# A change to a kernel

A Trainium2 kernel in raw Bass. Each change is traced through the code before it is run; then its result is given, and at the end why.

## The inputs

From the reference program:

~~~python
D_MODEL = 2048
BATCH = 1
SEQ = 256
DEPTH = 1
HEAD_DIM = 128
N_MIX_HEADS = D_MODEL // HEAD_DIM
A_HEADS = N_MIX_HEADS // 4
B_HEADS = (N_MIX_HEADS - A_HEADS) // 2
C_HEADS = N_MIX_HEADS - A_HEADS - B_HEADS
A_DK = HEAD_DIM
A_DV = HEAD_DIM
A_W = A_HEADS * A_DK
B_W = B_HEADS * HEAD_DIM
C_W = C_HEADS * HEAD_DIM
MIX_W = A_W + B_W + C_W
IN_SPLITS = [A_W, A_W, A_W, A_W, B_W, B_W, B_W, B_HEADS, C_W, C_W, C_W]
IN_COLS = sum(IN_SPLITS)
A_CHUNK = 64
B_Q_BLOCK = 128
C_BLOCK = 256
C_TOPK = 3
C_Q_BLOCK = 64
D_FF = 5632
CONV_W = 3
PLE_DIM = 256
EPS = 1e-6
TINY = 1e-30
NEG = -1e30
MIX_WIDTH = D_MODEL
BLOCK = 128
SWA_HEADS = 16
SWA_KV_HEADS = 2
SWA_HEAD_DIM = 64
SWA_GROUP = SWA_HEADS // SWA_KV_HEADS
WINDOW = 128
REL_BUCKETS = 32
REL_MAX_DIST = 128
MLA_HEADS = 8
MLA_Q_RANK = 384
MLA_KV_RANK = 128
MLA_NOPE_DIM = 128
MLA_ROPE_DIM = 64
MLA_V_DIM = 128
MLA_QK_DIM = MLA_NOPE_DIM + MLA_ROPE_DIM
ROPE_THETA = 10000.0
D_FF_2 = 4 * D_MODEL
OFF_SWA_Q = 0
def setup_inputs(seed=0):
    out = dict(first_inputs(seed))
    for name, value in second_inputs(seed + 1).items():
        if name != "x":
            out[name + "_2"] = value
    return out
def setup_inputs(seed=0):
    import zlib
    import numpy as np
    out = dict(_drawn_inputs(seed))
    spreads = {}
    factors = {'attn_norm': 3.946,
     'fox_bf': 4.395,
     'hgrn_onorm': 8.0,
     'fox_qnorm': 8.0,
     'fox_knorm': 8.0,
     'moba_qnorm': 8.0,
     'moba_knorm': 8.0,
     'ffn_norm': 4.233,
     'conv_b': 8.0,
     'ple_norm': 64.0,
     'b_mod_2': 5.096,
     'attn_norm_g_2': 8.0,
     'swa_sinks_2': 200.0,
     'rel_bias_2': 12.301,
     'mla_q_norm_g_2': 31.587,
     'mla_kv_norm_g_2': 38.469,
     'mlp_norm_g_2': 22.836,
     'final_norm_g_2': 21.845}
    for name, (base, spread) in spreads.items():
        noise = np.random.default_rng([zlib.crc32(name.encode()), seed]).standard_normal(out[name].shape)
        drawn = base * np.exp(spread * noise) if base else spread * noise
        out[name] = __import__('jax').numpy.asarray(drawn.astype(out[name].dtype))
    for name, factor in factors.items():
        out[name] = (out[name] * factor).astype(out[name].dtype)
    return out
~~~

## The kernel

This version passes the check below. Parts that the changes do not touch are left out, as marked.

~~~python
from contextlib import ExitStack
import numpy as np
import concourse.bass as bass
from concourse import mybir
F32 = mybir.dt.float32
F32R = mybir.dt.float32r
ACT = mybir.ActivationFunctionType
ALU = mybir.AluOpType
AX = mybir.AxisListType
P = 128
T = 256
DM = 2048
# ... lines 13 to 17 left out
A_H, B_H, C_H = 4, 6, 6
# ... lines 19 to 31 left out
U_A, U_B, U_C = 16, 19, 18
# ... lines 33 to 39 left out
RAW = 4
HS = 4
LOOK = 3
# ... lines 43 to 52 left out
HROWS = 32 + 2 * B_H
def stages(*names):
    return {n: i + 1 for i, n in enumerate(names)}
class Counts:
    def __init__(self, eng, **start):
        self.eng, self.n, self.i, self.per = eng, dict(start), None, {}
    def val(self, name, value):
        step = self.per.get(name, 0)
        return value + self.i * step if step else value
    def loop(self, times, body, **per):
        before = dict(self.n)
# ... lines 64 to 84 left out
def build(nc, a):
    ctx = ExitStack()
    with ctx:
# ... lines 88 to 90 left out
        def sem(name):
            return ctx.enter_context(nc.semaphore(name))
        raw = at("raw", [P, RAW, 2048], 0)
        wh = at("wh", [P, HS, 1024], 32, F32R)
        wl = at("wl", [P, HS, 1024], 48, F32R)
# ... lines 96 to 114 left out
        ones = at("ones", [P, P], 181.5)
# ... lines 116 to 121 left out
        small = at("small", [P, 64], 187.125)
        stat = lambda J, n: small[:, 8 * (J % 3) + 2 * n:8 * (J % 3) + 2 * n + 2]
        strip = small[:, 40:40 + 4 * B_H - 1]
        fqt = small[:, 24:24 + 2 * B_H]
# ... lines 126 to 136 left out
        kk = at("kk", [P, A_H, T], T0)
        kq = at("kq", [P, A_H, T], T0 + 4)
# ... lines 139 to 165 left out
        rcol = small[:, 24:26]
# ... lines 167 to 172 left out
        PS = [ctx.enter_context(nc.psum_tensor(f"ps{i}", [P, 512], F32)) for i in range(8)]
        rel_dram = nc.dram_tensor("rel_rows", [SWA_H, 384], F32, kind="Internal").ap()
        c_dram = nc.dram_tensor("c_silu", [KB, P], F32, kind="Internal").ap()
        s_raw = [sem(f"raw_loaded{i}") for i in range(RAW)]
        s_round, s_split, s_used, s_evac = map(sem, ("hi_rounded", "lo_ready", "half_used", "block_taken"))
        s_modl = [sem(f"mod_loaded{i}") for i in range(MOD_SLOTS)]
        s_modu, s_mod = sem("mod_used"), sem("mod_ready")
        s_dch = sem("dve_chain")
        s_par, s_p, s_c, s_hm, s_cs, s_cact = map(sem, (
            "params_loaded", "p_loaded", "c_loaded", "hmask_loaded", "cossin_loaded", "c_exp_ready"))
        s_crow, s_cw, s_cb = map(sem, ("c_silu_ready", "c_silu_written", "c_spread"))
        s_x = [sem(f"x_loaded{g}") for g in range(4)]
# ... lines 185 to 190 stand in the diff
        s_sq, s_sqh, s_sqs, s_ssq, s_rms, s_yn, s_yh, s_xs = map(sem, (
            "squares_ready", "squares_halved", "squares_added", "square_sums", "rms_ready", "normed",
            "x_hi_ready", "x_pair_ready"))
        s_ha, s_hv, s_hp = map(sem, ("hgrn_act", "hgrn_dve", "hgrn_pe"))
        s_hsq, s_hss, s_hrms, s_hr, s_hb, s_hn, s_qk = map(sem, (
            "head_squares", "head_square_sums", "head_rms", "head_rstd", "head_rstd_spread",
            "head_normed", "qk_ready"))
        s_vT, s_vt, s_fa, s_fv = map(sem, ("v_transposed", "v_tokens", "gate_act", "gate_dve"))
        s_sc, s_lg, s_nm, s_ex, s_pr, s_tr, s_pt, s_pv, s_oe = map(sem, (
            "scores_ready", "scores_taken", "neg_max_ready", "exp_ready", "probs_ready",
            "probs_transposed", "probsT_copied", "pv_ready", "out_taken"))
        s_rl, s_rp, s_rr, s_rw, s_rb = map(sem, (
            "rel_loaded", "rel_rows_psum", "rel_rows_sbuf", "rel_rows_written", "bias_loaded"))
        s_pm, s_kvr = map(sem, ("rope_swapped", "rope_done"))
        s_conv, s_gel, s_hy, s_hh, s_h = map(sem, ("conv_ready", "gelu_ready", "h_ready", "h_hi_ready", "h_pair_ready"))
        s_ps, s_pled = map(sem, ("ple_sigmoid", "ple_added"))
        s_lsq, s_rcol, s_rrow, s_yx = map(sem, ("last_squares", "root_by_token", "root_spread", "x_weighted"))
        s_fin, s_out = map(sem, ("final_ready", "out_stored"))
# ... lines 209 to 212 left out
        GAIN = {**{n: cols(n) for n in ("attn", "ffn", "ple")}, "attn2": gmod[:, 0:KB], "mlp2": gmod[:, KB:2 * KB]}
        FIRST = {}
        u0 = b0 = 0
        for name, nu, nb in (("A", U_A, 16), ("B", U_B, 19), ("C", U_C, 18), ("out", U_OUT, 16), ("outb", U_OUT, 16),
# ... lines 217 to 227 left out
        N_ATTN, N_FFN, N_PLE, N_ATTN2, N_MLP2, N_FINAL = range(6)
        XS = {}
        n = 0
        for name, k in (("attn", 16), ("mix", 16), ("ffn", 16), ("p", 2), ("ple", 16), ("attn2", 16),
                        ("mix2", 16), ("mlp2", 16), ("mlp2n", 16)):
            XS[name] = n
            n += k
        RSTD = {n: rstd_a if n == N_ATTN else rstd_b if n == N_ATTN2 else rstd for n in range(6)}
        def gemm_blocks(kind, h):
            if kind == "full":
# ... lines 238 to 243 left out
        NBLK = {"full": 1, "eight": 2, "quad": 4}
        XPAIR = [xs[:, k, :, :] for k in range(KB)]
        XFFN = XPAIR[0:8] + [xc[:, k, :, :] for k in range(8)]
        XP = [px[:, k, :, :] for k in range(2)]
        XD = [xd[:, k, :, :] for k in range(KB)]
        XOF = {"attn": XPAIR, "ffn": XFFN, "ple": XPAIR, "attn2": XD, "mlp2": XD}
        XLAT = [xlat[:, k, :, :] for k in range(4)]
        XMIX = {"out": [xm[:, k, :, :] for k in range(KB // 2)] + XPAIR[8:16], "out2": XPAIR[8:16] + XPAIR[0:8]}
        SCALED = {"B": U_A, "C": U_A + U_B, "out": U_A + U_B + U_C,
                  "pleg": U_A + U_B + U_C + 2 * (D_FF // P)}
# ... lines 254 to 259 stand in the diff
        FOX_V, FOX_J, MOBA_N = 8, 13, 2 * U_C - 8
        MOBA_V = {30: 0, 34: 1}
        MIX_AT = 29
        MOBA_J = 1
        REL_AT, VT_AT, LAT, SWA_EARLY, SWA_J = 24, 8, 19, 6, 8
        MLA_J = 2
# ... lines 266 to 286 left out
        def fox_job(h):
            sel = ident[0:B_H, h:h + 1]
            return dict(scores=lambda t: [(sec[:, S0 + h, qt(t)], sec[:, S0 + B_H + h, 0:keys(t)]),
                                          (sel.to_broadcast([B_H, P]), fnp[:, 1, 0:keys(t)])],
                        bias=causal, scale=1.0, slope=None, sink=None, row=lambda t: fqt[:, B_H * t + h:B_H * t + h + 1],
                        v=[vt[:, q, h * P:(h + 1) * P] for q in range(2)], rows=slice(0, P), out=mix[:, A_H + h, :])
        def moba_job(h):
            return dict(scores=lambda t: [(sec[:, S1 + h, qt(t)], sec[:, S1 + C_H + h, 0:keys(t)])],
                        bias=dist, scale=None, slope=SLOPES[h], sink=None,
                        v=[vt[:, q, h * P:(h + 1) * P] for q in range(2)], rows=slice(0, P), out=mix[:, A_H + B_H + h, :])
# ... lines 297 to 317 left out
        @block.sync
        def _(sp):
            def load_x(g):
                sp.dma_start(x[:, 4 * g:4 * g + 4, :], a["x"][:, 4 * g:4 * g + 4, :]).then_inc(s_x[g], 16)
            sp.dma_start(par[:, :], a["par"]).then_inc(s_par, 16)
            load_x(0)
# ... lines 324 to 332 stand in the diff
            sp.dma_start(hmask[:, :, :], a["hmask"]).then_inc(s_hm, 16)
            rounds, rest = divmod(UNITS - RAW, RAW)
            with sp.Fori(0, rounds) as i:
                for r in range(RAW):
                    sp.wait_ge(s_split, i * (2 * RAW) + 2 * r + 2)
                    sp.dma_start(raw[:, r:r + 1, :],
                                 a["w"][bass.ds(i * RAW + (RAW + r), 1), :, :].rearrange("a p n -> p a n")
                                 ).then_inc(s_raw[r], 16)
            for r in range(rest):
                u = RAW * (rounds + 1) + r
                sp.wait_ge(s_split, 2 * (u - RAW) + 2)
                sp.dma_start(raw[:, r, :], a["w"][u, :, :]).then_inc(s_raw[r], 16)
            for q in range(4):
                sp.wait_ge(s_fin, q + 1)
                sp.dma_start(a["out"][:, 4 * q:4 * q + 4, :], y[:, 4 * q:4 * q + 4, :]).then_inc(s_out, 16)
            sp.wait_ge(s_out, 64)
        @block.gpsimd
        def _(pool):
            pool.dma_start(crow[:, :], a["c"]).then_inc(s_c, 16)
            pool.wait_ge(s_raw[1], 16)
# ... lines 353 to 368 left out
            pool.wait_ge(s_xs, XS["p"] + 2)
# ... lines 370 to 375 left out
            pool.wait_ge(s_used, 2 * FIRST["in2"][0])
# ... lines 377 to 385 left out
        def _(pe):
            c = Counts(pe, h=0, b=0, hp=0)
            def unit(kind, src, xwait=None, between=None, joined=False):
                for half in range(2):
                    if between:
                        between(half)
                    hh, b = c.n["h"], c.n["b"]
                    pe.wait_ge(s_split, c.val("h", hh + 1))
                    hi, lo = wh[:, hh % HS, :], wl[:, hh % HS, :]
                    for bi, tiles, first, last in gemm_blocks(kind, half):
                        if first and b + bi >= 4:
                            pe.wait_ge(s_evac, c.val("b", b + bi - 3))
                        out = PS[(b + bi) % 4]
                        for n, (t, k) in enumerate(tiles):
                            if xwait is not None and (half == 0 or kind == "full"):
                                pe.wait_ge(s_xs, xwait + k + 1)
                            w = slice(t * P, (t + 1) * P)
                            s, e = first and n == 0, last and n == len(tiles) - 1
                            xh, xl, pair = src[k][:, 0, :], src[k][:, 1, :], src[k].rearrange("p a t -> p (a t)")
                            if joined:
                                N = xh.shape[-1]
                                nc.tensor.matmul(out[:, 0:N], hi[:, w], xh, start=s, stop=False)
                                nc.tensor.matmul(out[:, 0:N], hi[:, w], xl, start=False, stop=False)
                                m = nc.tensor.matmul(out[:, 0:N], lo[:, w], xh, start=False, stop=e)
                            elif e and not s:
                                nc.tensor.matmul(out[:, 0:T], lo[:, w], xh, start=False, stop=False)
                                m = nc.tensor.matmul(out[:, :], hi[:, w], pair, start=False, stop=True)
                            else:
                                nc.tensor.matmul(out[:, :], hi[:, w], pair, start=s, stop=e)
                                m = nc.tensor.matmul(out[:, 0:T], lo[:, w], xh, start=False,
                                                     stop=e, skip_group_check=e)
                    m.then_inc(s_used, 1)
                    c.n["h"] += 1
                c.n["b"] += NBLK[kind]
            def square_sums(n, g):
                pe.wait_ge(s_sqs, 4 * n + g + 1)
                nc.tensor.matmul(PS[4][:, 0:T], ones[:, :], sqs[:, g, :], start=g == 0, stop=g == 3).then_inc(s_ssq, 1)
# ... lines 423 to 480 left out
            def level(lv):
                pe.wait_ge(s_hv, HV[f"kq{lv}"] if lv else HV["silu_q"])
                for t in range(2 if lv < 128 else 1):
                    for h in range(A_H):
# ... lines 485 to 488 left out
            def hgrn(i):
                k, r = divmod(i - H_LV, H_STEP)
                if i == H_V:
                    pe.wait_ge(s_const, 48)
                    pe.wait_ge(s_scl, 3 * A_H)
                    for t in range(2):
                        for h in range(A_H):
                            m = nc.tensor.transpose(PS[6 + t][:, h * P:(h + 1) * P], sec[:, S1 + 8 + h, qt(t)],
                                                    ident[:, :])
                    m.then_inc(s_hp, 1)
                if r == 0 and 0 <= k <= len(LEVELS):
                    level(([0] + LEVELS)[k])
                if i == H_END + 1:
                    pe.wait_ge(s_ha, HA["at01"])
                    for h in range(A_H):
                        o, q, hc = PS[6 + h // 2], (h % 2) * T, slice(h * P, (h + 1) * P)
                        nc.tensor.matmul(o[:, q:q + P], vtok[:, 0, hc], atd[:, 0, hc], start=True, stop=True)
                        nc.tensor.matmul(o[:, q + P:q + T], vtok[:, 0, hc], at01[:, hc], start=True, stop=False)
                        m = nc.tensor.matmul(o[:, q + P:q + T], vtok[:, 1, hc], atd[:, 1, hc], start=False, stop=True)
                    m.then_inc(s_hp, 1)
                if i == H_END + 2:
                    pe.wait_ge(s_ha, HA["sq"])
                    for h in range(A_H):
                        m = nc.tensor.matmul(PS[4][0:A_H, 0:T], into(h, A_H), kq[:, h, :], start=h == 0, stop=h == A_H - 1)
                    m.then_inc(s_hp, 1)
                if i == H_END + 3:
                    pe.wait_ge(s_hv, HV["rstd"])
                    for h in range(A_H):
# ... lines 517 to 528 stand in the diff
                head_norm(0, i)
                if 0 <= i - FOX_V < B_H // 2:
                    pe.wait_ge(s_scl, SCALED["C"])
                    v_transposes(0, sec[:, S0 + 2 * B_H:S0 + 3 * B_H, :], i - FOX_V)
                for j in fox_steps(i):
                    if j == 0:
# ... lines 535 to 555 left out
            for u in range(U_C):
                unit("full", XPAIR, between=lambda q: fox(2 * u + q))
# ... lines 558 to 566 left out
            def eights(name, src, between, n):
                for u in range(U_OUT):
                    unit("eight", src[0:8], XS[name] if u == 0 else None, lambda q: between(2 * u + q))
                for u in range(U_OUT):
                    unit("eight", src[8:16], XS[name] + 8 if u == 0 else None,
                         lambda q: early_sums(n, 2 * u + q, SUM_EIGHT))
            eights("mix", XMIX["out"], moba, N_FFN)
            def down(buf):
                c.n["hp"] += CH
                pe.wait_ge(s_h, c.val("hp", c.n["hp"]))
                for _ in range(KB // 2):
                    unit("eight", hpairs(buf))
            def ups(src, n=CH, name=None, late_sums=None, joined=False):
                for j in range(n):
                    unit("full", src, XS[name] if name and j == 0 else None, joined=joined)
                    if j == 1 and late_sums is not None:
                        square_sums(late_sums, 2)
                        square_sums(late_sums, 3)
# ... lines 585 to 593 left out
            pe.wait_ge(s_xs, XS["p"] + 2)
            for _ in range(2 * U_PLEP):
                hh, b = c.n["h"], c.n["b"]
                pe.wait_ge(s_split, hh + 1)
                for q in range(2):
                    pe.wait_ge(s_evac, b + q - 3)
                    for r in range(2):
                        out = PS[(b + q) % 4][:, r * T:(r + 1) * T]
                        for k in range(2):
                            w = slice((4 * q + 2 * r + k) * P, (4 * q + 2 * r + k + 1) * P)
                            hi, lo = wh[:, hh % HS, w], wl[:, hh % HS, w]
# ... lines 605 to 607 left out
                m.then_inc(s_used, 1)
# ... lines 609 to 623 left out
            def swa(i):
# ... lines 625 to 632 left out
                if i == LAT + 1:
# ... lines 634 to 638 left out
                    nc.tensor.matmul(PS[7][:, T:2 * T], ones[:, :], hsq4[:, 3, :], start=True, stop=True).then_inc(s_hss, 1)
# ... lines 640 to 651 left out
            for n in range(2 * (U_UQ + U_UKV)):
# ... lines 653 to 665 left out
                pe.wait_ge(s_split, hh + 1)
                src = XLAT[0:3] if n < 2 * U_UQ else XLAT[3:4]
                for q in range(nb):
                    pe.wait_ge(s_evac, b - 3 if nb == 1 else b - 2)
                    for r in range(2):
                        out = PS[(b + q) % 4][:, r * T:(r + 1) * T]
                        for k, pair in enumerate(src):
                            t = (2 * q + r) * len(src) + k
                            hi, lo = wh[:, hh % HS, t * P:(t + 1) * P], wl[:, hh % HS, t * P:(t + 1) * P]
                            nc.tensor.matmul(out, hi, pair[:, 0, :], start=k == 0, stop=False)
                            nc.tensor.matmul(out, hi, pair[:, 1, :], start=False, stop=False)
                            m = nc.tensor.matmul(out, lo, pair[:, 0, :], start=False, stop=k == len(src) - 1)
                m.then_inc(s_used, 1)
# ... lines 679 to 694 left out
            pe.wait_ge(s_xs, XS["mlp2n"] + KB)
            for _ in range(NC2 // 2 - 1):
                for q in range(2):
                    down(hs2[q])
                    ups(XPAIR)
# ... lines 700 to 702 left out
            def token_sums(src, first, last):
                for t in range(2):
                    m = nc.tensor.matmul(PS[4 + t][:, 0:1], src[:, qt(t)], ones[:, 0:1], start=first, stop=last)
                m.then_inc(s_ssq, 1)
            def final_sums(i):
                if i in SUM_EIGHT:
                    g = SUM_EIGHT.index(i)
                    pe.wait_ge(s_sqs, 4 * N_FINAL + g + 1)
                    token_sums(sqs[:, g, :], g == 0, False)
            for u in range(KB // 2):
                unit("eight", hpairs(hs2[1]), between=lambda q: final_sums(2 * u + q))
# ... lines 714 to 722 left out
            m.then_inc(s_rrow, 1)
        @block.scalar
        def _(act):
            c = Counts(act, h=0, b=0, t=0, g=0, y=0, k=0)
            def rnd(h):
                if h < 2 * UNITS:
# ... lines 729 to 736 stand in the diff
                    if h >= HS:
                        act.wait_ge(s_used, c.val("h", h - HS + 1))
                    nc.scalar.activation(wh[:, h % HS, :], raw[:, u % RAW, (h % 2) * 1024:(h % 2 + 1) * 1024],
                                         ACT.Copy).then_inc(s_round, 1)
            def step(after=None, between=None, first=None, late=None):
                for q in range(2):
                    if first and q == 0:
                        first()
                    rnd(c.n["h"] + LOOK)
                    c.n["h"] += 1
                    if after and q == 0:
                        after()
                    if late and q == 1:
                        late()
                    if between:
                        between(q)
            def half_copy(tmps):
                n = c.n["t"]
                act.wait_ge(s_used, c.val("h", c.n["h"]))
# ... lines 756 to 758 left out
                nc.scalar.activation(tmps[:, n % slots, :], PS[c.n["b"] % 4][:, T:2 * T], ACT.Copy).then_inc(s_hc, 1)
# ... lines 760 to 762 left out
            low_half_a = lambda: half_copy(tk_a)
            def steps(n):
                for _ in range(n):
                    step()
            def latent_take(n):
                b, q = FIRST["uq"][1] + sum(LATENT_BANKS[:n]), LATENT_BANKS[n] - 1
                act.wait_ge(s_used, c.n["h"])
                act.wait_ge(s_evac, b)
                nc.scalar.activation(LATENT_DST[n][q], PS[(b + q) % 4][:, :], ACT.Copy).then_inc(s_evac, 1)
            def squares(n, g):
                if 4 * n + g >= 2:
                    act.wait_ge(s_sqs, 4 * n + g - 1)
                nc.scalar.activation(sq[:, g % 2, :, :], x[:, 4 * g:4 * g + 4, :], ACT.Square).then_inc(s_sq, 1)
            def early_squares(n, i, first, every, ready):
                g, r = divmod(i - first, every)
                if r == 0 and 0 <= g < 3:
                    ready(g)
                    squares(n, g)
            def root_table():
                nc.scalar.activation(small[:, 36:37], col("eps"), ACT.Sqrt)
# ... lines 783 to 785 left out
            def hi_x(name, ks):
                for k in ks:
                    nc.scalar.activation(XOF[name][k][:, 0, 0:T], x[:, k, :], ACT.Copy, scale=GAIN[name][:, k:k + 1]
                                         ).then_inc(s_yh, 1)
            def shift_hi(n, shift):
                act.wait_ge(s_mod, n + 1)
                nc.scalar.activation(xd[:, :, 0, T:T + 2], shift.unsqueeze(2).to_broadcast([P, KB, 2]), ACT.Copy
# ... lines 793 to 798 left out
            def his(phase, dsts, srcs):
                act.wait_ge(s_used, 2 * FIRST[phase][0])
                for d, s in zip(dsts, srcs):
                    nc.scalar.activation(d[:, 0, :], s, ACT.Copy).then_inc(s_yh, 1)
# ... lines 803 to 816 left out
            def v_copy(n, g, bank=None):
                act.wait_ge(s_vT, n + g + 1)
                nc.scalar.activation(vt[:, :, 2 * g * P:(2 * g + 2) * P],
                                     PS[6 + g % 2 if bank is None else bank][:, :].rearrange("p (t c) -> p t c", t=2), ACT.Copy).then_inc(s_vt, 1)
            def job_step(j0, make, n, j):
                if 0 <= j - 3 < n:
                    d, J = make(j - 3), j0 + j - 3
                    act.wait_ge(s_pv, J + 1)
                    nc.scalar.activation(d["out"], PS[7][d["rows"], 0:T], ACT.Copy).then_inc(s_oe, 1)
                if 0 <= j - 2 < n:
# ... lines 827 to 830 left out
                    nc.scalar.activation(probT[:, J % 2, :], PS[6][:, 0:3 * P], ACT.Copy).then_inc(s_pt, 1)
                if j < n:
                    d, J = make(j), j0 + j
                    act.wait_ge(s_nm, J + 1)
                    for t in range(2):
                        p, top = prob[:, J % 3, part(t)], stat(J, 0)[:, t:t + 1]
                        m = nc.scalar.activation(p, p, ACT.Exp, bias=top, accum_out=stat(J, 1)[:, t:t + 1])
# ... lines 838 to 854 stand in the diff
                if i == 6:
                    root(N_ATTN)
            q4, f4, g4 = (sec[:, S1 + o:S1 + o + 4, :] for o in (0, 4, 12))
            def hgrn(i):
                k, r = divmod(i - H_LV, H_STEP)
                if i == H_EXP:
                    act.wait_ge(s_scl, A_H)
                    nc.scalar.activation(kq[:, :, :], f4, ACT.Exp, scale=-1.0).then_inc(s_ha, 1)
                    act.wait_ge(s_hv, HV["lb_d"])
                    nc.scalar.activation(small[:, 20:24], small[:, 16:20], ACT.Exp).then_inc(s_ha, 1)
                if i == H_LN:
                    act.wait_ge(s_hv, HV["ln_in"])
                    nc.scalar.activation(f4, f4, ACT.Ln)
                    nc.scalar.activation(kq[:, :, :], kq[:, :, :], ACT.Ln, scale=1.0 / LN_SPLIT).then_inc(s_ha, 1)
                if i == H_SIGQ:
                    act.wait_ge(s_hv, HV["w_free_q"])
                    act.wait_ge(s_scl, 2 * A_H)
                    nc.scalar.activation(kq[:, :, :], q4, ACT.Sigmoid).then_inc(s_ha, 1)
                if i == H_V + 1:
                    act.wait_ge(s_cw, 16)
                    act.wait_ge(s_hp, HP["vT"])
                    for t in range(2):
                        m = nc.scalar.activation(vtok[:, t, :], PS[6 + t][:, :], ACT.Copy)
                    m.then_inc(s_ha, 1)
                if i == H_GATE:
                    act.wait_ge(s_scl, U_A)
                    nc.scalar.activation(gsig[:, :, :], g4, ACT.Sigmoid).then_inc(s_ha, 1)
                if r == 1 and 0 <= k < len(LEVELS):
                    act.wait_ge(s_hv, HV[f"dec{LEVELS[k]}"])
                    nc.scalar.activation(kq[:, :, :], kq[:, :, :], ACT.Exp).then_inc(s_ha, 1)
                if i == H_END:
                    act.wait_ge(s_hp, HP["lvl128"])
                    nc.scalar.activation(at01[:, :], PS[4][:, :], ACT.Copy).then_inc(s_ha, 1)
                if i == H_END + 1:
                    act.wait_ge(s_hp, HP["o"])
                    for g in range(2):
                        m = nc.scalar.activation(kq[:, 2 * g:2 * g + 2, :].rearrange("p a t -> p (a t)"),
                                                 PS[6 + g][:, :], ACT.Square)
                    m.then_inc(s_ha, 1)
                if i == H_END + 2:
# ... lines 895 to 902 stand in the diff
                if i == 0:
                    act.wait_ge(s_hv, HV["done"])
                    act.wait_ge(s_scl, SCALED["C"])
                head_norm(0, S0, i)
                if 0 <= i - FOX_V < B_H // 2:
                    v_copy(0, i - FOX_V)
# ... lines 909 to 916 left out
                for j in fox_steps(i):
                    if j == 0:
                        act.wait_ge(s_fT, 1)
                        nc.scalar.activation(fqt, PS[7][:, 0:2 * B_H], ACT.Copy).then_inc(s_fq, 1)
# ... lines 921 to 929 left out
            for u in range(U_C):
                step(between=lambda q: fox(2 * u + q), first=low_half_a)
            def moba(i):
# ... lines 933 to 938 left out
                for h in out_taken(moba_steps, i):
                    act.wait_ge(s_oe, J_MOBA + h + 1)
                    his("out", XMIX["out"][A_H + B_H + h:], [mix[:, A_H + B_H + h, :]])
            low_half_a()
            def eights(phase, jobs_done, between, n, into_next, mixed, begin=None):
                for u in range(U_OUT):
                    step(between=lambda q: between(2 * u + q))
# ... lines 946 to 952 left out
                act.wait_ge(s_xs, XS[mixed] + 16)
                if begin:
                    begin()
                for u in range(U_OUT):
                    step(between=lambda q: second(2 * u + q))
# ... lines 958 to 960 left out
                squares(n, 3)
# ... lines 962 to 975 left out
            def h_hi(buf, j):
                c.n["y"] += 1
                act.wait_ge(s_hy, c.val("y", c.n["y"]))
                nc.scalar.activation(buf[:, j, 0, :], yf[:, (c.n["y"] - 1) % 2, :], ACT.Copy).then_inc(s_hh, 1)
# ... lines 980 to 994 left out
            def hi_p():
                act.wait_ge(s_p, 16)
                for k in range(2):
                    nc.scalar.activation(XP[k][:, 0, :], pin[:, k, :], ACT.Copy).then_inc(s_yh, 1)
# ... lines 999 to 1013 left out
            def proj_take(n):
                act.wait_ge(s_used, c.n["h"])
                act.wait_ge(s_evac, FIRST["plep"][1] + 2 * n)
                for q in range(2):
                    nc.scalar.activation(mix[:, 4 * n + 2 * q:4 * n + 2 * q + 2, :].rearrange("p a t -> p (a t)"),
                                         PS[(FIRST["plep"][1] + 2 * n + q) % 4][:, :], ACT.Copy).then_inc(s_evac, 1)
# ... lines 1020 to 1043 left out
            def shifted(j):
                if j == 1:
                    act.wait_ge(s_used, 2 * FIRST["pleg"][0])
# ... lines 1047 to 1050 left out
            def rel_rows(i):
                if i == REL_AT + 1:
                    act.wait_ge(s_rp, 1)
                    nc.scalar.activation(rrow[:, :], PS[5][0:SWA_H, 0:384], ACT.Copy).then_inc(s_rr, 1)
# ... lines 1055 to 1065 left out
            def swa(i):
                if i == VT_AT + 1:
                    act.wait_ge(s_vT, 7)
                    nc.scalar.activation(vt[:, 0, 0:T], PS[7][:, 0:T], ACT.Copy).then_inc(s_vt, 1)
# ... lines 1070 to 1077 left out
                for k in (0, 1, 2) if i == LAT + 5 else (3,) if i == LAT + 6 else ():
                    act.wait_ge(s_qk, 2 + k // 3)
                    nc.scalar.activation(XLAT[k][:, 0, :], sec2[:, CQ + k, :], ACT.Copy).then_inc(s_ch, 1)
# ... lines 1081 to 1134 left out
            def weighted(k):
# ... lines 1136 to 1140 left out
                nc.scalar.activation(y[:, k, :], x[:, k, :], ACT.Copy, scale=cols("final")[:, k:k + 1]).then_inc(s_yx, 1)
# ... lines 1142 to 1145 left out
            act.wait_ge(s_used, 2 * (UNITS - KB // 2))
# ... lines 1147 to 1155 left out
        def _(dve):
# ... lines 1157 to 1162 left out
            def sub(h):
                if h < 2 * UNITS:
                    dve.wait_ge(s_round, c.val("h", h + 1))
                    nc.vector.tensor_tensor(wl[:, h % HS, :], raw[:, (h // 2) % RAW, (h % 2) * 1024:(h % 2 + 1) * 1024],
                                            wh[:, h % HS, :].bitcast(F32), ALU.subtract).then_inc(s_split, 1)
            def half(before=None, after=None, pre=None):
                if pre:
                    pre()
                if before:
                    dve.wait_ge(s_used, c.val("h", c.n["h"]))
# ... lines 1173 to 1177 left out
            def tail(before):
                dve.wait_ge(s_used, c.val("h", c.n["h"]))
# ... lines 1180 to 1247 left out
            def lo_x(name, ks):
                for k in ks:
                    dve.wait_ge(s_yh, XS[name] + k + 1)
                    b = XOF[name][k]
                    nc.vector.scalar_tensor_tensor(b[:, 1, 0:T], x[:, k, :], GAIN[name][:, k:k + 1],
                                                   b[:, 0, 0:T].bitcast(F32), ALU.mult, ALU.subtract).then_inc(s_xs, 1)
# ... lines 1254 to 1261 left out
            def lo(ready, pair, src, shift=None):
                dve.wait_ge(s_yh, ready + 1)
                hi = pair[:, 0, :].bitcast(F32)
                if shift is None:
                    m = nc.vector.tensor_tensor(pair[:, 1, :], src, hi, ALU.subtract)
                else:
                    m = nc.vector.scalar_tensor_tensor(pair[:, 1, :], src, shift, hi, ALU.add, ALU.subtract)
                m.then_inc(s_xs, 1)
            def square_adds(n, g):
                q = g % 2
                dve.wait_ge(s_sq, 4 * n + g + 1)
                nc.vector.tensor_tensor(sq[:, q, 0:2, :], sq[:, q, 0:2, :], sq[:, q, 2:4, :], ALU.add).then_inc(s_sqh, 1)
                dve.wait_ge(s_sqh, 4 * n + g + 1)
                if n:
                    dve.wait_ge(s_ssq, 4 * n + g - 3)
                nc.vector.tensor_tensor(sqs[:, g, :], sq[:, q, 0, :], sq[:, q, 1, :], ALU.add).then_inc(s_sqs, 1)
            def early_adds(n, i, first, every):
                g, r = divmod(i - first, every)
                if r == 0 and 0 <= g < 3:
                    square_adds(n, g)
            def normed(ks):
                for k in ks:
                    if k >= 4:
                        dve.wait_ge(s_xs, XS["mlp2n"] + k - 3)
                    nc.vector.scalar_tensor_tensor(yn[:, k % 4, :], x[:, k, :], GAIN["mlp2"][:, k:k + 1], rstd[:, 0:T],
                                                   ALU.mult, ALU.mult).then_inc(s_yn, 1)
            def normed_lo(ks):
                for k in ks:
                    lo(XS["mlp2n"] + k, XPAIR[k], yn[:, k % 4, :], SH2[:, k:k + 1])
            def head_norm(m, s0, gq, gk, i):
                if i == 3:
# ... lines 1293 to 1295 left out
                    low = slice(32, HROWS)
                    nc.vector.tensor_tensor(hpair[low, :], hrs[low, :], hpair[low, :].bitcast(F32), ALU.subtract
# ... lines 1298 to 1304 left out
            def job_step(j0, make, n, j):
                if j < n:
# ... lines 1307 to 1310 left out
                    for t in range(2):
# ... lines 1312 to 1314 left out
                        elif d["slope"] is None:
# ... lines 1316 to 1333 left out
                    for t in range(2):
                        p = prob[:, J % 3, part(t)]
                        m = nc.vector.tensor_scalar(p, p, stat(J, 1)[:, t:t + 1], None, ALU.mult)
                    m.then_inc(s_pr, 1)
            nc.vector.memset(ones[:, :], 1.0).then_inc(s_ones, 1)
            link(nc.vector.memset(strip, 0.0))
# ... lines 1340 to 1355 stand in the diff
                    link(nc.vector.reciprocal(cexp[:, :], cexp[:, :]))
                    nc.vector.tensor_tensor(crow[:, :], crow[:, :], cexp[:, :], ALU.mult).then_inc(s_crow, 1)
                if i == 6:
                    rms_ready(N_ATTN)
            keep = lambda base: lambda j: take_scaled(sec[:, base + j, :], tk_a, rstd_a)
            A_DST = [4, 5, 6, 7, 0, 1, 2, 3, *range(8, 16)]
            q4, f4, i4, g4 = (sec[:, S1 + o:S1 + o + 4, :] for o in (0, 4, 8, 12))
            lbd, lbe, lbs, lbc, oml = (small[:, o:o + 4] for o in (16, 20, 24, 28, 32))
            def decays(k):
                lv, prev = LEVELS[k], ([0] + LEVELS)[k]
                b = cum if lv == 128 else f4
                n = A_H * T // (2 * lv)
# ... lines 1368 to 1374 left out
                mask = hmask[:, 0 if prev == 0 else 1 + LVL.index(prev), :].unsqueeze(1).to_broadcast([P, A_H, P])
                for t in range(2):
                    ps = PS[4 + t][:, :].rearrange("p (h s) -> p h s", h=A_H)
                    dst = atd[:, t, :].rearrange("p (h s) -> p h s", h=A_H)
# ... lines 1379 to 1388 left out
            def hgrn(i):
                k, r = divmod(i - H_LV, H_STEP)
# ... lines 1391 to 1399 left out
                if i in H_REC:
                    n = 2 * H_REC.index(i)
                    link(nc.vector.reciprocal(kq[:, n:n + 2, :], kq[:, n:n + 2, :]))
                if i == H_KEY:
                    link(*[nc.vector.scalar_tensor_tensor(kk[:, h, :], kk[:, h, :], oml[:, h:h + 1], kq[:, h, :],
                                                          ALU.mult, ALU.mult) for h in range(A_H)])
                    link(*[nc.vector.tensor_scalar(kq[:, h, :], kq[:, h, :], oml[:, h:h + 1], lbc[:, h:h + 1],
                                                   ALU.mult, ALU.add) for h in range(A_H)])
# ... lines 1408 to 1410 left out
                if i == H_SCAN:
# ... lines 1412 to 1414 left out
                    for h in range(A_H):
                        for t in range(2):
                            m = nc.vector.tensor_tensor_scan(cum[:, h, qt(t)], ones[:, :], f4[:, h, qt(t)], 0.0,
                                                             ALU.mult, ALU.add)
                    link(m)
                if i == H_SCAN + 1:
                    for h in range(A_H):
                        for t in range(4):
                            s = slice(64 * t, 64 * t + 64)
                            m = nc.vector.tensor_tensor_scan(f4[:, h, s], ones[:, 0:64], f4[:, h, s], 0.0,
# ... lines 1425 to 1443 left out
                if i == H_END + 2:
                    dve.wait_ge(s_hv, HV["silu_g"])
                    dve.wait_ge(s_ha, HA["rms"])
                    nc.vector.reciprocal(kk[0:A_H, 0, :], kk[0:A_H, 0, :]).then_inc(s_hv, 1)
# ... lines 1448 to 1538 left out
            def gates(n, first=None, lo_first=None, mod=lambda j: mods(1), rooted=None):
                def late():
                    rms_ready(rooted)
                    dve.wait_ge(s_used, c.n["h"])
# ... lines 1543 to 1562 left out
            def lo_p():
                for k in range(2):
                    dve.wait_ge(s_yh, XS["p"] + k + 1)
                    nc.vector.tensor_tensor(XP[k][:, 1, :], pin[:, k, :], XP[k][:, 0, :].bitcast(F32), ALU.subtract
                                            ).then_inc(s_xs, 1)
# ... lines 1568 to 1703 left out
            def mla(i):
                mods(i % 2)
                for h in out_taken(mla_steps, i - 1):
                    lo(XS["mix2"] + 8 + h, XMIX["out2"][8 + h], mix[:, 8 + h, :])
# ... lines 1708 to 1760 left out
def kernel(**inputs):
# ... lines 1762 to 1765 left out
    def feature_major(m):
        return np.ascontiguousarray(m.T.reshape(-1, P, m.shape[0]).transpose(1, 0, 2))
    def tiles(m):
        k, n = m.shape
        return m.reshape(k // P, P, n // P, P).transpose(2, 1, 0, 3)
    w = np.zeros((UNITS, P, 2, 8, P), f32)
    at = [0]
    def put(t, per_half):
        b, _, k, _ = t.shape
        if per_half == 0:
            w[at[0]:at[0] + b] = t.reshape(b, P, 2, 8, P)
            at[0] += b
        else:
            t = t.reshape(b // (2 * per_half), 2, per_half, P, k, P).transpose(0, 3, 1, 2, 4, 5)
# ... lines 1780 to 1789 stand in the diff
    put(tiles(w_in[:, o + B_H:o + B_H + 3 * c_w]), 0)
    for k in (0, KB // 2):
        put(tiles(i["w_out"][0])[:, :, k:k + KB // 2, :], 1)
    gate, up, down = (i[k][0] for k in ("w_gate", "w_up", "w_down"))
    n = CH * P
    for c in range(NC1 + 1):
# ... lines 1796 to 1811 left out
    uq = i["w_uq_2"][0].reshape(MLA_QR, MLA_H, MLA_N + MLA_R)
    put(tiles(np.concatenate([uq[:, :, MLA_N:].reshape(MLA_QR, -1), uq[:, :, :MLA_N].reshape(MLA_QR, -1)], axis=1)), 2)
    ukv = i["w_ukv_2"][0].reshape(MLA_KVR, MLA_H, MLA_N + HD)
    put(tiles(np.concatenate([ukv[:, :, MLA_N:].reshape(MLA_KVR, -1), ukv[:, :, :MLA_N].reshape(MLA_KVR, -1)], axis=1)), 4)
# ... lines 1816 to 1826 left out
    def param(name, v):
        o, k = COLS[name]
        par[:, o:o + k] = v.reshape(k, P).T
    for name, key in (("attn", "attn_norm"), ("ffn", "ffn_norm"), ("ple", "ple_norm"), ("attn2", "attn_norm_g_2"),
# ... lines 1831 to 1836 left out
    par[:, COLS["sink"][0]:COLS["sink"][0] + SWA_H] = i["swa_sinks_2"].reshape(-1)[order]
    taps = np.concatenate([i["conv_w"][0], i["conv_b"]], axis=0).reshape(4, -1, P)
    par[:, COLS["conv"][0]:] = taps.transpose(2, 1, 0).reshape(P, -1)
# ... lines 1840 to 1852 left out
    rel = np.concatenate([i["rel_bias_2"][:, order], np.full((1, SWA_H), NEG, f32)], axis=0)
# ... lines 1854 to 1878 left out
~~~

## The check

Each version is built for the chip and then run in the instruction-level simulator with its race detector on. The run must end, and the outputs must be finite and agree with the reference within bounds. A version can fail by a data race, a semaphore race, a deadlock, NaN or inf, wrong values, a read of memory that it has not written, or a refusal by the build. The simulator fills memory that was never written with NaN and refuses most reads of bytes that still belong to an earlier tile. The race detector takes semaphore waits and drains, with what follows from them, as order. Queue order serves between TensorE's matmuls and transposes, except in the row-tile case below; on another engine it does not order a compute instruction's write after an earlier compute instruction's read, whatever the distance. It also counts as data races, when nothing orders them, two engines on one PSUM bank and 32-partition quadrant, reads included; two matmuls from different row tiles of one tiling mode into one bank and quadrant; and two Pool instructions in which different Q7 cores both read or both write the same 16 partitions, the cores being counted from each operand's start partition. A wait on an engine's compute instruction covers its earlier compute instructions. Most reads of SBUF or PSUM bytes last written under another tensor's name are refused, padding included.

## Change 1, to the kernel above

~~~diff
--- before.py
+++ after.py
@@ -185,6 +185,7 @@
         s_w0, s_const = sem("first_half_loaded"), sem("constants_loaded")
         s_hc, s_scl, s_tap = sem("low_half_copied"), sem("block_scaled"), sem("last_tap_ready")
         s_ones = sem("ones_ready")
+        s_w2 = sem("third_half_loaded")
         s_pick, s_fT, s_fq = sem("selectors_ready"), sem("gate_sums_transposed"), sem("gate_sums_by_query")
         s_sh = sem("shift_split")
         s_ch, s_cl = sem("latent_hi_ready"), sem("latent_pair_ready")
@@ -254,6 +255,7 @@
         SCALED["in2"] = SCALED["pleg"] + U_PLEG
         SCALED["ffn2"] = SCALED["in2"] + U_IN2
         hpairs = lambda buf, n=CH: [buf[:, j, :, :] for j in range(n)]
+        FIRST_BLOCKS, ENTRY_SUMS = 4, (4, 6)
         MOD_UNIT = 5
         JOB_LAG = 3
         LEVELS = LVL + [128]
@@ -324,9 +326,11 @@
             sp.dma_start(raw[:, 0, 0:1024], a["w"][0, :, 0:1024]).then_inc(s_w0, 16)
             load_x(1)
             sp.dma_start(raw[:, 0, 1024:2048], a["w"][0, :, 1024:2048]).then_inc(s_raw[0], 16)
+            sp.dma_start(raw[:, 1, 0:1024], a["w"][1, :, 0:1024]).then_inc(s_w2, 16)
+            sp.dma_start(raw[:, 1, 1024:2048], a["w"][1, :, 1024:2048]).then_inc(s_raw[1], 16)
             load_x(2)
             load_x(3)
-            for u in range(1, RAW):
+            for u in range(2, RAW):
                 sp.dma_start(raw[:, u, :], a["w"][u, :, :]).then_inc(s_raw[u], 16)
             for dst, src in ((ident[:, :], a["ident"]), (dist[:, :], a["dist"]), (causal[:, :], a["causal"])):
                 sp.dma_start(dst, src).then_inc(s_const, 16)
@@ -517,12 +521,47 @@
                         m = nc.tensor.matmul(PS[4 + h // 2][:, (h % 2) * T:(h % 2 + 1) * T], spread(h, A_H),
                                              kk[0:A_H, 0, :], start=True, stop=True)
                     m.then_inc(s_hp, 1)
-            for u in range(U_A):
-                unit("full", XPAIR, XS["attn"] if u == 0 else None, lambda q: hgrn(2 * u + q))
-                if u in (1, 2):
-                    pe.wait_ge(s_ones, 2)
-                    square_sums(N_ATTN, 2 * u - 2)
-                    square_sums(N_ATTN, 2 * u - 1)
+            def first_blocks():
+                for h in range(2 * FIRST_BLOCKS):
+                    q, t = divmod(h, FIRST_BLOCKS)
+                    if h in ENTRY_SUMS:
+                        g = 2 * ENTRY_SUMS.index(h)
+                        square_sums(N_ATTN, g)
+                        square_sums(N_ATTN, g + 1)
+                    hi, lo = wh[:, h % HS, :], wl[:, h % HS, :]
+                    pe.wait_ge(s_round, h + 1)
+                    if h:
+                        pe.wait_ge(s_split, h + 1)
+                    for g in range(2):
+                        low = []
+                        for k in range(4 * g, 4 * g + 4):
+                            pair = XPAIR[8 * q + k]
+                            if t == 0:
+                                pe.wait_ge(s_xs, XS["attn"] + 8 * q + k + 1)
+                            last = q == 1 and k == 7
+                            high = lambda: nc.tensor.matmul(PS[t][:, :], hi[:, k * P:(k + 1) * P],
+                                                            pair.rearrange("p a t -> p (a t)"),
+                                                            start=q == 0 and k == 0, stop=last)
+                            if last:
+                                nc.tensor.matmul(PS[t][:, 0:T], lo[:, k * P:(k + 1) * P], pair[:, 0, :], start=False, stop=False)
+                                m = high()
+                                continue
+                            high()
+                            if h == 0:
+                                low.append(k)
+                            else:
+                                m = nc.tensor.matmul(PS[t][:, 0:T], lo[:, k * P:(k + 1) * P], pair[:, 0, :], start=False, stop=False)
+                        if h == 0:
+                            pe.wait_ge(s_split, 1)
+                        for k in low:
+                            m = nc.tensor.matmul(PS[t][:, 0:T], lo[:, k * P:(k + 1) * P], XPAIR[k][:, 0, :], start=False, stop=False)
+                    m.then_inc(s_used, 1)
+                    c.n["h"] += 1
+                c.n["b"] += FIRST_BLOCKS
+            pe.wait_ge(s_ones, 2)
+            first_blocks()
+            for u in range(FIRST_BLOCKS, U_A):
+                unit("full", XPAIR, between=lambda q: hgrn(2 * u + q))
             for u in range(U_A, U_A + U_B):
                 unit("full", XPAIR, between=lambda q: hgrn(2 * u + q))
             def fox(i):
@@ -729,8 +768,10 @@
                     u = h // 2
                     if h == 0:
                         act.wait_ge(s_w0, 16)
-                    elif h == 1:
-                        act.wait_ge(s_raw[0], 16)
+                    elif h == 2:
+                        act.wait_ge(s_w2, 16)
+                    elif h in (1, 3):
+                        act.wait_ge(s_raw[u], 16)
                     elif h % 2 == 0:
                         v = 16 * (u // RAW + 1)
                         act.wait_ge(s_raw[u % RAW], v + c.i * (c.per["h"] * 16 // (2 * RAW)) if c.per else v)
@@ -838,17 +879,23 @@
                         if d["sink"] is not None:
                             m = nc.scalar.activation(stat(J, 2)[:, t:t + 1], d["sink"], ACT.Exp, bias=top)
                     m.then_inc(s_ex, 1)
-            act.wait_ge(s_par, 16)
-            for g in range(4):
+            def entry_x(g):
                 act.wait_ge(s_x[g], 16)
                 hi_x("attn", range(4 * g, 4 * g + 4))
-                if g < LOOK:
-                    rnd(g)
-            squares(N_ATTN, 0)
-            squares(N_ATTN, 1)
+            act.wait_ge(s_ones, 1)
+            nc.scalar.activation(small[:, 36:37], ones[:, 0:1], ACT.Copy)
+            act.wait_ge(s_par, 16)
+            entry_x(0)
+            rnd(0)
+            entry_x(1)
+            rnd(1)
+            rnd(2)
+            entry_x(2)
             def entry(i):
-                if i < 2:
-                    squares(N_ATTN, 2 + i)
+                if i == 0:
+                    entry_x(3)
+                if i < 4:
+                    squares(N_ATTN, i)
                 if i == 2:
                     act.wait_ge(s_c, 16)
                     nc.scalar.activation(cexp[:, :], crow[:, :], ACT.Exp, scale=-1.0).then_inc(s_cact, 1)
@@ -895,8 +942,14 @@
                     act.wait_ge(s_hp, HP["var"])
                     nc.scalar.activation(kk[0:A_H, 0, :], PS[4][0:A_H, 0:T], ACT.Sqrt, scale=1.0 / HD,
                                          bias=col("eps")[0:A_H, :]).then_inc(s_ha, 1)
-            for u in range(U_A):
-                step(between=lambda q: (entry(2 * u + q), hgrn(2 * u + q)), first=low_half_a if u else None)
+            for i in range(2 * FIRST_BLOCKS):
+                if i > FIRST_BLOCKS:
+                    low_half_a()
+                rnd(c.n["h"] + LOOK)
+                c.n["h"] += 1
+                entry(i)
+            for u in range(FIRST_BLOCKS, U_A):
+                step(between=lambda q: hgrn(2 * u + q), first=low_half_a)
             for u in range(U_A, U_A + U_B):
                 step(between=lambda q: hgrn(2 * u + q), first=low_half_a)
             def fox(i):
@@ -1340,16 +1393,20 @@
             nc.vector.memset(into(0, 1), 1.0).then_inc(s_ones, 1)
             dve.wait_ge(s_ones, 2)
             dve.wait_ge(s_par, 16)
-            for g in range(4):
+            def entry_x(g):
                 dve.wait_ge(s_x[g], 16)
                 lo_x("attn", range(4 * g, 4 * g + 4))
-                if g < LOOK:
-                    sub(g)
+            entry_x(0)
+            sub(0)
+            entry_x(1)
+            sub(1)
+            sub(2)
+            entry_x(2)
             def entry(i):
-                if i < 3:
-                    square_adds(N_ATTN, i)
-                if i == 2:
-                    square_adds(N_ATTN, 3)
+                if i == 0:
+                    entry_x(3)
+                if 0 < i < 5:
+                    square_adds(N_ATTN, i - 1)
                 if i == 3:
                     dve.wait_ge(s_cact, 1)
                     link(nc.vector.tensor_scalar(cexp[:, :], cexp[:, :], 1.0, None, ALU.add))
@@ -1780,10 +1837,14 @@
             n = t.shape[0]
             w[at[0]:at[0] + n, :, :, 0:per_half * k] = t.reshape(n, P, 2, per_half * k, P)
             at[0] += n
+    def row_halves_apart(n):
+        t = w[0:n].transpose(2, 0, 1, 3, 4).copy()
+        w[0:n] = t.reshape(n, 2, P, 8, P).transpose(0, 2, 1, 3, 4)
     w_in = i["w_in"][0]
     a_w, b_w, c_w = A_H * HD, B_H * HD, C_H * HD
     o = 4 * a_w + 3 * b_w
     put(tiles(w_in[:, a_w:2 * a_w]), 0)
+    row_halves_apart(A_H)
     put(tiles(w_in[:, 0:a_w]), 0)
     put(tiles(w_in[:, 2 * a_w:o]), 0)
     put(tiles(w_in[:, o:o + P]), 0)
~~~

### Trace

1. Hunks in order.
 - New semaphore `s_w2`.
 - Constants `FIRST_BLOCKS = 4` and `ENTRY_SUMS = (4, 6)`.
 - SP: `raw[:, 1]` is loaded in two halves (`s_w2`, then `s_raw[1]`), ahead of x groups 2 and 3.
 - PE: units 0..3 become `first_blocks()`. It touches banks 0..3, bank 4 for the sums, and `s_round`, `s_split`, `s_xs`, `s_used`, with `s_sqs` and `s_ssq` for the sums.
 - ACT `rnd`: load waits for h = 2 and h = 3.
 - ACT prologue: a write to `small[:, 36:37]`, a reordered entry, squares moved to i = 0..3.
 - ACT loop: eight half steps with `low_half_a` at i = 5, 6, 7, then units 4 onward.
 - DVE: prologue and `entry` shifted by one.
 - Host: `row_halves_apart(A_H)` permutes units 0..3.

2. Host layout. `w[0:4]` is (4, P, 2, 8, P). `transpose(2, 0, 1, 3, 4)` gives (2, 4, P, 8, P), whose first two axes flatten to 4q + t. `reshape(n, 2, P, 8, P)` places flat index h at unit h//2, half h%2. The PE uses `q, t = divmod(h, FIRST_BLOCKS)`. Half 5 is q = 1, t = 1 and sits in unit 2, second half, which is what `rnd(5)` reads. Tile k there is K chunk 8q + k, matching `XPAIR[8 * q + k]`. The first put supplies exactly four blocks (a_w = 512), so no other block is disturbed.

3. Loads. `rnd(0)` waits on `s_w0`, `rnd(1)` on `s_raw[0]` at 16, `rnd(2)` on `s_w2`, and `rnd(3)` on `s_raw[u]` with u = 1 at 16. `rnd(4)` takes the even branch: u = 2, v = 16. Does `s_raw[1]` keep one increment of 16 per generation? Yes: only the second half increments it. Unit 5 reloads slot 1 after `s_split` reaches 4, hence after `rnd(3)` waited for 16, so no two DMAs fill that semaphore at once. DVE `sub(h)` waits on `s_round`, so it inherits the load order. Unit 5 also overwrites the half that `s_w2` covered, and `sub(2)` and `sub(3)` precede split 4. Closed.

4. PSUM groups. For t = 0..3 the `start` matmul is q = 0, k = 0 over all 512 columns of `PS[t]`. Four groups are open, but each is in its own bank; the Trainium skill's PSUM page says a first matmul clears the accumulate bits of its own bank and quadrants only. The low matmuls add to columns 0..255 after that start. At h = 0, `low` is kept until `pe.wait_ge(s_split, 1)`, still after k = 0's high. At q = 1, k = 7 the low goes first and the high over the whole bank carries `stop`. Every weight tile gets one high and one low: at h = 0 the list covers k = 0..3, then 4..7. The lambda is called at once, so its late binding does no harm. `m` is always the last matmul of the half. Square sums at h = 4 and 6 use bank 4, with start at g = 0 and stop at g = 3.

5. Operand readiness on PE. At h = 0 the high reads `wh` after `s_round` reaches 1 and the pair after `s_xs` reaches k + 1. For t > 0 the x waits are skipped: h = 1..3 use k 0..7, already waited for at h = 0, and h = 5..7 use 8..15, waited for at h = 4. `wl` is read only after split h + 1. Slot reuse: `rnd(4)` waits for used 1, and `sub(4)` waits for round 5, which follows it. Closed.

6. Deadlock on the entry path. ACT runs x0, rnd 0, x1, rnd 1, rnd 2, x2; then i = 0: rnd 3, x3, squares 0; i = 1: rnd 4 (used 1), squares 1; i = 2: rnd 5 (used 2), squares 2 (`s_sqs` 1). The printed DVE prologue has the same order. `entry(1)` gives sqs 1, `entry(2)` sqs 2, `entry(3)` sqs 3, `entry(4)` sqs 4. Squares 3 at i = 3 needs sqs 2. PE h = 4 needs sqs 2, from `entry(2)`, and x 9..16, from `entry_x(2)` in the prologue and `entry(0)`. PE h = 6 needs sqs 4, which needs squares 3. At i = 6 ACT waits for used 6, does rnd 9 (used 6), then `root(N_ATTN)`, which needs the sums that PE issues before half 6. No printed wait points backward.

7. Square buffers: squares 2 overwrites `sq[:, 0]` after sqs 1, which `square_adds` raises on its last read of that slot. Squares 3 is guarded by sqs 2. `squares(N_ATTN, 3)` reads x group 3 after `entry_x(3)` waited for `s_x[3]`. Closed.

8. Evacuation. ACT `low_half_a` at i = 5 has `c.n["h"]` = 5, so used 5 covers halves 0..4, and block 0 is complete after half 4. i = 6 and 7 take blocks 1 and 2; unit 4's `first` at h = 8 takes block 3 once half 7 is done. PE is then working in a later bank, and `unit` for block 4 waits for `s_evac` 1. The call count equals the old one: one per unit after the first.

9. Does the DVE take a block too early? Its A loop is unchanged and left out, as is `take_scaled`. If it took block 0 at half 2, it would meet an unfinished block. The printed `keep` takes with `rstd_a`, and `rms_ready(N_ATTN)` is called in `entry(6)`, so a scaled take comes after that point in DVE order. From half 7, blocks 0..2 exist under both layouts (old: used 6; new: used 7). The ACT copies arrive at i = 5..7, and the subs run ahead of PE. The exact take position stays unseen; nothing printed contradicts it.

10. Dropped `hgrn` calls for i < 8 on ACT and PE. ACT's first branch with work, `H_EXP`, waits on `s_scl` at A_H = 4. Block 3 is copied only at h = 8 in the old order too, so that branch cannot lie below 8 in a kernel that ends. PE's `H_V` waits for 12 scaled blocks. Nothing is lost.

11. New ACT Copy into `small[:, 36:37]` from `ones[:, 0:1]`. The ones memset raises `s_ones` to 1 on DVE, before the second memset's increment on that same engine. Columns: stat 0..23, `fqt` 24..35, `lbd` to `oml` 16..35, `rcol` 24..25, `strip` from 40, so 36 meets only `root_table`. That later ACT write follows ACT waits on `s_used`, which in turn follow earlier ACT rounds. PE waits for `s_ones` 2 before the sums read `ones`. Closed.

12. Weighing. No printed line yields a fault. The riskiest access is the evacuation of banks 0..3 under the new half order; ACT's part is closed by `act.wait_ge(s_used, c.val("h", c.n["h"]))` at h = 5..8, and the DVE part rests on `rstd_a` being ready only after `entry(6)`. The forecast is a pass, with the unseen DVE loop as the remaining doubt.

Verdict before the run: it passes the check (chance of passing: 82 in 100).

### Result

The version passed the check. It also gave the right result on a Trainium2 chip.

## Why change 1 passed

A near version failed with a semaphore race:

~~~text
SemaphoreRace: Activation (I-15444) waits for semaphore $126 first_half_loaded >= 16, which can be met by SP (I-128) (incremented it to 16) and also by SP (I-131) (incremented it to 32): on hardware the wait may pass after either.
~~~

From that version to this one:

~~~diff
--- before.py
+++ after.py
@@ -186,4 +186,5 @@
         s_hc, s_scl, s_tap = sem("low_half_copied"), sem("block_scaled"), sem("last_tap_ready")
         s_ones = sem("ones_ready")
+        s_w2 = sem("third_half_loaded")
         s_pick, s_fT, s_fq = sem("selectors_ready"), sem("gate_sums_transposed"), sem("gate_sums_by_query")
         s_sh = sem("shift_split")
@@ -326,5 +327,5 @@
             load_x(1)
             sp.dma_start(raw[:, 0, 1024:2048], a["w"][0, :, 1024:2048]).then_inc(s_raw[0], 16)
-            sp.dma_start(raw[:, 1, 0:1024], a["w"][1, :, 0:1024]).then_inc(s_w0, 16)
+            sp.dma_start(raw[:, 1, 0:1024], a["w"][1, :, 0:1024]).then_inc(s_w2, 16)
             sp.dma_start(raw[:, 1, 1024:2048], a["w"][1, :, 1024:2048]).then_inc(s_raw[1], 16)
             load_x(2)
@@ -769,5 +770,5 @@
                         act.wait_ge(s_w0, 16)
                     elif h == 2:
-                        act.wait_ge(s_w0, 32)
+                        act.wait_ge(s_w2, 16)
                     elif h in (1, 3):
                         act.wait_ge(s_raw[u], 16)
~~~

The likeliest place to break was the new split load of unit 1. SP issues four half-unit DMAs with no wait among them, and ACT must know which half landed. The rule is on the Trainium skill's DMA page: the writes of DMAs through one engine are unordered, and two in flight sharing a semaphore let early engine completions of one fill the other's count.

The passing version gives the third half its own `s_w2`, and ACT waits `act.wait_ge(s_w2, 16)` at h == 2. `s_w0` is then incremented only by the first half. `s_raw[0]` and `s_raw[1]` each carry one second-half load until the slot's reload, which waits for `s_split` at 2 or 4.

The near version put the third half on `s_w0` and waited for 32 at h == 2. Its message blames a wait for 16, which by the printed code is the one at h == 0. SP I-128 brings the semaphore to 16 and I-131 to 32; by issue order these are likely the loads of `raw[:, 0, 0:1024]` and `raw[:, 1, 0:1024]`. On a chip, `rnd(0)` could then read weights not fully landed; no chip run of the near version is shown. The passing version also gave the right result on a Trainium2 chip.

The trace in hindsight. The forecast was right. Step 3 decided it: each early `rnd` has its own load semaphore, though it questioned only `s_raw[1]` and never said why the third half may not share `s_w0`.

Step 8 slips in "PE is then working in a later bank": for block 3's copy at h = 8, PE moves on to block 4, which is `PS[0]`; the other copies fit, and the `s_evac` wait it quotes protects bank 0. The recounts of 15 copies and of halves 5 to 8 hold.

Step 9 rested on the left-out DVE loop; steps 10 and 11 partly on constants and uses not printed. The pass settles those doubts for the simulator, and the right result on the chip agrees.

To carry over. When a load is split into several DMAs in flight together, check that each wait for a single part has a semaphore which no other part in flight increments.
